# A change to a kernel

A Trainium2 kernel in raw Bass. Each change is traced through the code before it is run; then its result is given, and at the end why.

## The inputs

From the reference program:

~~~python
D_MODEL = 1024
BATCH = 1
SEQ = 512
DEPTH = 2
DEC_BATCH = 8
DEC_SEQ = 1
PAST_LEN = 1024
PAGE_SIZE = 128
HEAD_DIM = 64
ROT_DIM = HEAD_DIM // 4
ROPE_THETA = 500000.0
ATTN_SCALE = HEAD_DIM ** -0.5
A_HEADS = 12
A_KV_HEADS = 4
IDX_HEADS = 8
IDX_DIM = 64
IDX_SCALE = (IDX_HEADS * IDX_DIM) ** -0.5
TOPK_MAX = 256
B_GROUPS = ((128, 1), (512, 4), (2048, 16))
B_HEADS = 4
MEM_LEN = 256
MEM_HEADS = 4
D_FF = 2816
EPS = 1e-6
Q_BLOCK = 128
N_A = (DEPTH + 1) // 2
N_B = DEPTH // 2
A_IN = (A_HEADS + 2 * A_KV_HEADS + MEM_HEADS) * HEAD_DIM + IDX_HEADS * IDX_DIM + IDX_DIM + IDX_HEADS
A_OUT = (A_HEADS + MEM_HEADS) * HEAD_DIM
B_IN = (len(B_GROUPS) * 3 * B_HEADS + MEM_HEADS) * HEAD_DIM
B_OUT = (B_HEADS + MEM_HEADS) * HEAD_DIM
kernel_name = 'dsa_dilated_hybrid_decoder_step'
~~~

The reference program's inputs, by name, type and shape:

~~~text
x_prompt: float32 [1, 512, 1024]
x_sample: float32 [8, 1, 1024]
cache_kv_a: float32 [1, 80, 128, 2, 4, 64]
cache_kidx_a: float32 [1, 80, 128, 64]
state_kv_b1: float32 [1, 8, 128, 2, 4, 64]
state_kv_b2: float32 [1, 8, 512, 2, 4, 64]
state_kv_b3: float32 [1, 8, 1024, 2, 4, 64]
cache_mem_kv: float32 [2, 8, 256, 2, 4, 64]
page_table: int32 [8, 8]
mem_prompt: float32 [1, 256, 1024]
ffn_norm: float32 [2, 2, 1024]
w_ffn_in: float32 [2, 2, 1024, 5632]
w_ffn_out: float32 [2, 2, 2816, 1024]
mix_norm: float32 [2, 1024]
mem_norm: float32 [2, 1024]
w_mem_kv: float32 [2, 1024, 512]
w_in_a: float32 [1, 1024, 2120]
w_out_a: float32 [1, 1024, 1024]
w_in_b: float32 [1, 1024, 2560]
w_out_b: float32 [1, 512, 1024]
final_norm: float32 [1024]
~~~

## The kernel

This version passes the check below. Parts that the changes do not touch are left out, as marked.

~~~python
from contextlib import ExitStack
import concourse.bass as bass
from concourse import mybir
F32 = mybir.dt.float32
F32R = mybir.dt.float32r
I32 = mybir.dt.int32
ALU = mybir.AluOpType
ACT = mybir.ActivationFunctionType
AX_X = mybir.AxisListType.X
P = 128
D = 1024
KT = D // P
SEQ, NSAMP = 512, 8
T = SEQ + NSAMP
# ... lines 15 to 20 left out
MEM = 256
# ... lines 22 to 29 left out
CH = 2048
# ... lines 31 to 50 left out
    for what, kind, layer in (("key", "idx", 0), ("key", "mem", 0), ("key", "a", 0), ("value", "mem", 0),
                              ("value", "a", 0), ("key", "mem", 1), ("key", "b", 1), ("value", "mem", 1),
                              ("value", "b", 1)):
# ... lines 54 to 69 left out
def pairs_mem(first_out):
    return [dict(kind="mem", blk=blk, tile=tile, cols=MEM, kv=2 * tile, out=first_out + tile)
# ... lines 72 to 74 left out
def build(nc, ins, outs):
    plan, n_chunks = chunk_plan()
    with ExitStack() as ctx:
        def sb(name, shape, dt=F32):
            return ctx.enter_context(nc.sbuf_tensor(name, shape, dt))
        def sem(name):
            return ctx.enter_context(nc.semaphore(name))
        arena_at = (nc.sbuf_base + 31) // 32 * 32
        arena = sb("arena", [P, (2 * KT + 24) * T + 4 * CH])
        def placed(name, shape, dt, at):
            return nc.alloc_sbuf_tensor_at(name, shape, dt, offset=arena_at + 4 * at)
        y = sb("y", [P, KT, T])
        X_AT, ACT_AT, W_AT = 0, 2 * KT * T, (2 * KT + 24) * T
        xh = placed("xh", [P, KT, T], F32R, X_AT)
        xl = placed("xl", [P, KT, T], F32R, X_AT + KT * T)
        acth = placed("acth", [P, 12, T], F32R, ACT_AT)
        actl = placed("actl", [P, 12, T], F32R, ACT_AT + 12 * T)
        raw = sb("raw", [P, 2, CH])
        wh = placed("wh", [P, 2, CH], F32R, W_AT)
        wl = placed("wl", [P, 2, CH], F32R, W_AT + 2 * CH)
        tg = sb("tg", [P, 2, T])
        tu = sb("tu", [P, 2, T])
# ... lines 97 to 100 left out
        memk = sb("memk", [P, 2, 2, MEM])
        memv = sb("memv", [P, 2, 2, MEM])
        gains = sb("gains", [P, 9, KT])
        cosf = sb("cosf", [P, T])
        sinf = sb("sinf", [P, T])
        ident = sb("ident", [P, P])
        ones = sb("ones", [P, P])
        causal = sb("causal", [P, P])
        small = sb("small", [P, 64 + 64 + 96 + 8 + 32])
# ... lines 110 to 126 left out
        ring = sb("ring", [P, 2, CH])
        ring_w = placed("ring_w", [P, 4, CH], F32, W_AT)
        pages = sb("pages", [1, NSAMP * NPAGE], I32)
        epsb = sb("epsb", [P, 1])
        e8, selm, offb = small[0:8, 0:64], small[0:64, 64:72], small[0:32, 232:256]
# ... lines 132 to 134 left out
        tiles = placed("tiles", [P, 16, T], F32, ACT_AT)
        VALUES_AT = ACT_AT + 16 * T
        a_tiles = [tiles[:, i, :] for i in range(16)]
        a_v = placed("a_v", [P, NBLK, 256], F32, VALUES_AT)
        a_vs = placed("a_vs", [8, 256], F32, VALUES_AT + 3584)
        a_maskb = placed("a_maskb", [P, 1152], F32, VALUES_AT + 1280)
        a_sc = placed("a_sc", [P, 1152], F32, VALUES_AT + 2432)
        b_tiles = a_tiles[:14]
        b_v = placed("b_v", [P, 3, NBLK, 256], F32, VALUES_AT)
        b_vs = placed("b_vs", [8, 3, 256], F32, VALUES_AT + 3072)
# ... lines 145 to 147 left out
        pbuf = placed("pbuf", [P, 2 * KT * T], F32, X_AT)
        ptb = placed("ptb", [P, 2, 512], F32, X_AT + 3072)
        oinv = tg[:, :, 2 * P:3 * P]
        diag = tg[:, :, 0:2 * P].rearrange("p s (h q) -> p s h q", h=2)
        ot = placed("ot", [P, KT, T], F32, X_AT + KT * T)
# ... lines 153 to 156 left out
        qa = qblk[:, 0:512]
        arow, mrow = work, tu[:, 0, 0:MEM]
        arowt = qblk[:, 512:1536].rearrange("p (i r) -> p i r", r=P)
        mrowt = tu[:, 1, 0:256].rearrange("p (i r) -> p i r", r=P)
        arown = grp[0:NSAMP, :]
        rows_out = work[:, 0:1024].rearrange("p (n c) -> p n c", c=256)
        OUT_AT = [96, 0]
        mraw = placed("mraw", [P, KT, MEM], F32, ACT_AT)
        mh = [placed("mh0", [P, KT, MEM], F32R, ACT_AT + 2048),
# ... lines 166 to 172 stand in the diff
        ps = ctx.enter_context(nc.psum_tensor("ps", [P, 8, 512], F32))
        psf = ps[:, :, :].rearrange("p b c -> p (b c)")
        def halves(x):
# ... lines 176 to 182 stand in the diff
        w_head = sem("w_head"); w_rest = sem("w_rest"); w_used = sem("w_used")
        x_head = sem("x_head"); x_rest = sem("x_rest"); sq_ready = sem("sq_ready"); ssum_done = sem("ssum_done")
        rms_ready = sem("rms_ready"); rms_read = sem("rms_read"); tok_read = sem("tok_read")
        rstd_ready = sem("rstd_ready"); rtok_ready = sem("rtok_ready")
        gate_ready = sem("gate_ready"); up_ready = sem("up_ready")
        silu_ready = sem("silu_ready"); hid_ready = sem("hid_ready")
        act_head = sem("act_head"); act_rest = sem("act_rest"); y_added = sem("y_added")
        m_head = sem("m_head"); m_rest = sem("m_rest"); m_sq = sem("m_sq"); m_sum = sem("m_sum")
        m_rms = sem("m_rms"); m_sqrt = sem("m_sqrt"); m_rstd = sem("m_rstd"); m_first = sem("m_first")
        mkv_done = sem("mkv_done")
        t_ready = sem("t_ready"); raw_ready = sem("raw_ready"); swapped = [sem("swapped0"), sem("swapped1")]; swap_zeroed = sem("swap_zeroed")
        sin_ready = sem("sin_ready"); cos_ready = sem("cos_ready"); roped = sem("roped")
        v_ready = sem("v_ready"); v_done = sem("v_done"); out_first = sem("out_first")
        iw_ready = sem("iw_ready"); iw_done = sem("iw_done")
        ix_ready = sem("ix_ready"); ix_relu = sem("ix_relu"); ix_added = sem("ix_added")
        chain_done = sem("chain_done"); mask_ready = sem("mask_ready")
        sought = sem("sought"); sample_masked = sem("sample_masked")
        rows_scored = sem("rows_scored"); rows_masked = sem("rows_masked"); rows_exp = sem("rows_exp")
        rows_turned = sem("rows_turned"); rows_copied = sem("rows_copied"); rows_inverse = sem("rows_inverse")
        rows_back = sem("rows_back"); rows_stored = sem("rows_stored")
        six_relu = sem("six_relu"); six_sum = sem("six_sum"); six_done = sem("six_done")
        q_zeroed = sem("q_zeroed"); q_placed = sem("q_placed")
        r_loaded = [sem(f"r_loaded{i}") for i in range(SLOTS)]
        r_used = sem("r_used")
        s_ready = sem("s_ready"); s_masked = sem("s_masked"); nmax_ready = sem("nmax_ready")
        exp_ready = sem("exp_ready"); den_ready = sem("den_ready"); p_ready = sem("p_ready")
        pt_ready = sem("pt_ready"); pt_copied = sem("pt_copied"); pv_done = sem("pv_done"); o_stored = sem("o_stored")
        o_ready = sem("o_ready"); o_scale = sem("o_scale")
        ot_head = sem("ot_head"); ot_rest = sem("ot_rest")
        v_moved = sem("v_moved")
        bmask_loaded = [sem("bmask_loaded0"), sem("bmask_loaded1")]
        out_written = sem("out_written"); fin_ready = sem("fin_ready"); copied = sem("copied")
# ... lines 215 to 263 left out
        def slot(i):
            return ring[:, i, :] if i < 2 else ring_w[:, i - 2, :]
# ... lines 266 to 290 left out
        def page_number(eng, at, src):
            return eng.value_load(pages[0:1, at:at + 1], min_val=0, max_val=ins[src].shape[0] - 1)
        def page_numbers(eng, it):
            return [page_number(eng, it["first"] * NPAGE + k, "kpool") for k in range(NPAGE)]
        def load_pages(eng, it, numbers):
            src = "kpool" if it["what"] == "key" else "vpool"
            for k, page in enumerate(numbers):
                eng.dma_start(slot(it["slot"])[:, k * 256:(k + 1) * 256],
                              ins[src][bass.ds(page, 1)].rearrange("a p c -> (a p) c")).then_inc(r_loaded[it["slot"]], 16)
# ... lines 300 to 309 stand in the diff
            for t, src in ((cosf, "cos"), (sinf, "sin"), (causal, "causal")):
                sp.dma_start(t[:, :], ins[src]).then_inc(rope_loaded, 16)
            sp.dma_start(pages[:, :], ins["pages"]).then_inc(pages_loaded, 16)
            def load(n, src):
                sp.wait_ge(w_head, n - 1)
                sp.wait_ge(w_rest, n - 1)
                sp.dma_start(raw[:, n % 2, 0:src.shape[1]], src).then_inc(w_loaded[n % 2], 16)
            def load_loop(n0, src, first, count, cols):
                with sp.Fori(0, count // 2) as i:
                    for b in range(2):
                        sp.wait_ge(w_head, 2 * i + (n0 + b - 1))
                        sp.wait_ge(w_rest, 2 * i + (n0 + b - 1))
                        sp.dma_start(raw[:, (n0 + b) % 2, 0:cols],
                                     src[bass.ds(2 * i + (first + b), 1)].rearrange("a p c -> (a p) c"))\
                            .then_inc(w_loaded[(n0 + b) % 2], 16)
            def ffn_loads(f):
                n = plan[f"ffn{f}"]
                for h in range(2):
                    count = HALF_TILES[h]
                    load_loop(n, ins["w_ffn_in"], f * FT + h * HALF_TILES[0], count, CH)
                    if f == 0:
                        for m in range(KT):
                            load(n + count + m, ins[f"w_ffn_out{h}"][m])
                            index_pages(h * KT + m)
                    else:
                        load_loop(n + count, ins[f"w_ffn_out{h}"], f * KT, KT, count * P)
                    n += count + KT
            def swaps(M, i):
                for t in (2 * i - 4, 2 * i - 3):
# ... lines 339 to 341 left out
                    sp.wait_ge(raw_ready, M["tile0"] + t + 1)
                    sp.wait_ge(swap_zeroed, M["layer"] + 1)
                    if k >= 2:
                        sp.wait_ge(roped, k - 1)
                    for h in (0, HD):
                        for to, at in ((h, h + HD // 8), (h + HD // 8, h)):
                            sp.dma_start(tu[to:to + HD // 8, k % 2, :], M["tiles"][t][at:at + HD // 8, :])\
                              .then_inc(swapped[k % 2], 16)
            kept = {}
            def ring_loads(kind, what, layer):
                for it in items:
                    if (it["kind"], it["what"], it["layer"]) != (kind, what, layer):
                        continue
                    if kind == "a":
                        numbers = kept[it["first"]] if it["first"] in kept else page_numbers(sp, it)
                    if it["after"] is not None:
                        sp.wait_ge(r_used, it["after"] + 1)
                    if it["slot"] >= 2:
                        sp.wait_ge(w_used, mixers[layer]["out_chunk"])
                    if kind == "a":
                        load_pages(sp, it, numbers)
                    else:
                        src = ins[f"{kind}_{what}"] if kind == "b" else ins[f"mem_{what}"][layer]
                        sp.dma_start(slot(it["slot"])[:, 0:src.shape[2]], src[it["first"] // ITEMS[kind][0]])\
                            .then_inc(r_loaded[it["slot"]], 16)
            def index_pages(part):
                b, k0 = part // 2, part % 2 * (NPAGE // 2)
                numbers = [page_number(sp, b * NPAGE + k0 + k, "kidx") for k in range(NPAGE // 2)]
                for k, page in enumerate(numbers):
                    at = (b % 4 // 2 * NPAGE + k0 + k) * P
                    sp.dma_start(ring[64 * (b % 2):64 * (b % 2) + 64, b // 4, at:at + P],
                                 ins["kidx"][bass.ds(page, 1)].rearrange("a p c -> (a p) c")).then_inc(r_loaded[b // 4], 16)
            load(2, ins["w_mem"][2])
            load(3, ins["w_mem"][3])
            sp.wait_ge(pages_loaded, 16)
            ffn_loads(0)
            for i in range(9):
                load(plan["in_a"] + i, ins["w_in_a"][i])
                swaps(mixers[0], i)
            for i in range(2):
                load(plan["out_a"] + i, ins["w_out_a"][i])
            ring_loads("mem", "key", 0)
            for it in items_of("a", "key", 0)[0:KEPT]:
                kept[it["first"]] = page_numbers(sp, it)
# ... lines 386 to 388 left out
            load(plan["out_a"] + 2, ins["w_out_a"][2])
            load(plan["out_a"] + 3, ins["w_out_a"][3])
# ... lines 391 to 393 left out
            for i in range(10):
                load(plan["in_b"] + i, ins["w_in_b"][i])
                swaps(mixers[1], i)
            for i in range(2):
                load(plan["out_b"] + i, ins["w_out_b"][i])
            def values_moved(g):
                for blk in range(NBLK):
                    sp.wait_ge(v_done, mixers[1]["v0"] + 5 * g + blk + 1)
                    for r in range(4):
                        sp.dma_start(b_v[32 * blk:32 * blk + 32, g, r, :], b_nat[g][r:P:4, blk, :]).then_inc(v_moved, 16)
            values_moved(1)
            for r in range(2):
                sp.dma_start(b_mask[r], ins["mask_b"][r]).then_inc(bmask_loaded[r], 16)
# ... lines 407 to 411 left out
            for r in range(2, 4):
                sp.wait_ge(s_masked, 2 * (first_b + 2 * (r - 1)))
                sp.dma_start(b_mask[r % 2], ins["mask_b"][r]).then_inc(bmask_loaded[r % 2], 16)
            ffn_loads(3)
            for m in range(KT):
                sp.wait_ge(fin_ready, m + 1)
                sp.dma_start(outs["y"][:, m, :], y[:, m, :]).then_inc(out_written, 16)
            sp.wait_ge(out_written, 16 * (2 + 4 + 3 + KT))
            sp.wait_ge(copied, 16 * 3 * NSAMP)
        @block.tensor
        def _(pe):
# ... lines 423 to 425 left out
            def product(out, heads, rests, xheads, xrests, nk, before=None):
                for kt in range(nk):
                    if before is not None:
                        before(kt)
                    for i, (w, x) in enumerate(((heads, xheads), (heads, xrests), (rests, xheads))):
                        for o, moving in zip(out, x(kt)):
                            mm = pe.matmul(o, w(kt), moving, start=(kt == 0 and i == 0),
                                           stop=(kt == nk - 1 and i == 2))
                return mm
            def by_halves(buf):
                return lambda kt: [buf[:, kt, h * TH:(h + 1) * TH] for h in range(2)]
            def tile_of(buf, slot, t, width=2):
                return lambda kt: buf[:, slot, (kt * width + t) * P:(kt * width + t + 1) * P]
            def two_banks(b):
                return [ps[:, b + h, 0:TH] for h in range(2)]
            def rms(norm, bank, tok_bank=None):
                pe.wait_ge(ssum_done, KT * (norm + 1))
                for h in range(2):
                    mm = pe.matmul(ps[:, bank + h, 0:TH], ones[:, :], ssum[:, h * TH:(h + 1) * TH], start=True, stop=True)
                if tok_bank is not None:
                    for g in range(2):
                        for tb in range(5 - g):
                            cols, c = tokens(tb, g), rtok_col(tb, g)
                            mm = pe.matmul(ps[0:(NSAMP if tb == 4 else P), tok_bank, c:c + 1], ssum[:, cols],
                                           ones[:, 0:1], start=True, stop=True)
                mm.then_inc(rms_ready, 1)
# ... lines 452 to 458 stand in the diff
                                       stop=True)
                    mm.then_inc(m_rms, 1)
                for layer in range(2):
                    def m_ready(kt, layer=layer):
                        pe.wait_ge(m_head, KT * layer + kt + 1)
                        pe.wait_ge(m_rest, KT * layer + kt + 1)
                    for part in range(2):
                        n = 2 * layer + part
# ... lines 467 to 485 stand in the diff
            def ffn(f):
                n, g, acc, norm = plan[f"ffn{f}"], FT * f, FFN_ACC[f], FFN_NORM[f]
                for h in range(2):
                    count = HALF_TILES[h]
                    def in_chunk(n_, slot, s, gates=None):
                        chunk_ready(n_)
                        for t in range(2):
                            mm = product(two_banks(4 * s + 2 * t), tile_of(wh, slot, t), tile_of(wl, slot, t),
                                         by_halves(xh), by_halves(xl), KT, gates if t == 0 else None)
# ... lines 495 to 499 left out
                    def x_ready(kt):
                        pe.wait_ge(x_head, KT * norm + kt + 1)
# ... lines 502 to 519 left out
                    def out_chunk(n_, slot, b, gates=None):
                        chunk_ready(n_)
                        product(two_banks(4 * b), tile_of(wh, slot, 0, 1), tile_of(wl, slot, 0, 1), by_halves(acth),
# ... lines 523 to 536 left out
            def tiles_in(M, first, last):
                norm, T0 = M["norm"], M["tile0"]
                def x_ready(kt):
                    pe.wait_ge(x_head, KT * norm + kt + 1)
                    pe.wait_ge(x_rest, KT * norm + kt + 1)
                for t in range(first, last):
                    if t < last:
# ... lines 544 to 553 left out
                        mm = product(two_banks(2 * (t % 3)), tile_of(wh, n % 2, t % 2), tile_of(wl, n % 2, t % 2),
                                     by_halves(xh), by_halves(xl), KT, x_ready if t == 0 else None)
                        if M["layer"] == 0 and 0 <= t - SEEK_TILE < len(SHIFTS):
                            pe.wait_ge(sought, t - SEEK_TILE + 1)
                            mm = pe.matmul(ps[:, 2 * (t % 3), SEEK_COL:SEEK_COL + 1], grp[:, :], passed, start=True,
# ... lines 559 to 565 left out
            def values_in(M):
                pe.wait_ge(raw_ready, M["tile0"] + M["ntiles"])
                for i, (g, tb) in enumerate(M["v_units"]):
# ... lines 569 to 575 left out
                    product([ps[0:rows, 2 * (i % 3), 0:256]], lambda kt: xh[:, kt, tokens(tb, 0)],
                            lambda kt: xl[:, kt, tokens(tb, 0)], lambda kt: [wh[:, n % 2, kt * 256:(kt + 1) * 256]],
                            lambda kt: [wl[:, n % 2, kt * 256:(kt + 1) * 256]], KT).then_inc(done, 1)
# ... lines 579 to 658 left out
            def rows_step(what):
# ... lines 660 to 695 left out
                else:
                    pe.wait_ge(rows_copied, 2)
                    pe.transpose(scored[0:NSAMP, 0:P], arow[:, PAST:COLS_A], ident[:, :]).then_inc(rows_turned, 1)
# ... lines 699 to 708 left out
            def rows_step_b(what):
# ... lines 710 to 738 left out
                elif what == "turn_mem_b":
                    pe.wait_ge(rows_exp, 3)
                    for i in range(2):
                        mm = pe.transpose(turned[:, i * P:(i + 1) * P], mrow[:, i * P:(i + 1) * P], ident[:, :])
                    mm.then_inc(rows_turned, 1)
                else:
                    pe.wait_ge(rows_exp, 4)
                    pe.wait_ge(rows_copied, 4)
                    for i, w in enumerate(KEYS_B):
                        pe.transpose(scored[0:w, i * P:(i + 1) * P], brow[:, i * P:i * P + w], ident[:, :])
                    for i in range(3):
                        at = sum(KEYS_B) + NSAMP * i
                        mm = pe.transpose(turned[0:NSAMP, i * P:(i + 1) * P], brow[:, at:at + NSAMP], ident[:, :])
# ... lines 752 to 783 left out
            def rows_finish():
                for n in range(4):
                    for p in range(2):
                        at = 1024 * (1 - n // 2) + 512 * p + 240 * (n % 2)
                        mm = pe.transpose(psf[:, at:at + P], rows_out[:, n, p * P:(p + 1) * P], ident[:, :])
                mm.then_inc(rows_back, 1)
            def indexer():
                pe.wait_ge(raw_ready, 6)
                pe.wait_ge(roped, 5)
                for tb in range(NBLK):
                    mm = pe.transpose(ps[:, 4, tb * 8:tb * 8 + 8], a_tiles[5][0:8, tb * P:(tb + 1) * P], ident[0:8, 0:8])
                mm = pe.matmul(ps[0:64, 5, 0:8], e8, a_tiles[5][0:8, SEQ:T], start=True, stop=True)
                mm.then_inc(iw_ready, 1)
                k = 0
                for blk in range(1, NBLK):
                    for h in range(8):
# ... lines 800 to 802 left out
                        pe.matmul(ps[:, k % 4, 0:(blk + 1) * P], a_tiles[h // 2][rows, blk * P:(blk + 1) * P],
# ... lines 804 to 808 left out
                for pair in range(NSAMP // 2):
# ... lines 810 to 812 left out
                    for j, keys in enumerate((slot(it["slot"])[:, o:o + 512], slot(it["slot"])[:, o + 512:o + PAST],
                                              a_tiles[4][:, SEQ:T])):
                        mm = pe.matmul(ps[0:64, j, 0:keys.shape[1]], stat, keys, start=(pair == 0), stop=(pair == 3))
# ... lines 816 to 818 left out
                for j, (at, w) in enumerate(((0, 512), (512, 512), (PAST, NSAMP))):
                    mm = pe.matmul(ps[:, 4 + j, 0:w], iws[:, :], work[0:64, at:at + w], start=True, stop=True)
                mm.then_inc(six_sum, 1)
                pe.wait_ge(six_done, 3)
            def tiles_out(M):
# ... lines 824 to 826 left out
                    pe.wait_ge(ot_rest, M["ot0"] + kt + 1)
                pe.wait_ge(rows_stored, M["layer"] + 1)
                for m in range(KT):
                    n = M["out_chunk"] + m // per
                    if m % per == 0:
                        chunk_ready(n)
                    if m >= 2:
                        pe.wait_ge(y_added, acc + m - 1)
                    done, _ = out_done(M, m)
# ... lines 836 to 842 stand in the diff
            pe.wait_ge(rope_loaded, 16 * 3)
            tiles_in(A, 0, 6)
            indexer()
            tiles_in(A, 6, 16)
            values_in(A)
            attend(0, pairs[0])
            rows_finish()
            tiles_out(A)
            ffn(1)
# ... lines 852 to 863 left out
        def _(act):
            def split(n, i=None):
                more = 0 if i is None else i
                act.wait_ge(w_loaded[n % 2], 16 * more + 16 * (n // 2 + 1))
                if n >= 2:
                    act.wait_ge(w_used, 2 * more + (n - 1))
                act.activation(wh[:, n % 2, :], raw[:, n % 2, :], ACT.Copy).then_inc(w_head, 1)
            copies = [0]
            def copy_state(count):
                for _ in range(count):
# ... lines 874 to 876 left out
                    act.dma_start(outs[f"state{which}"][b], ins[f"state{which}"][b]).then_inc(copied, 16)
                    copies[0] += 1
            def prepare(norm, m, acc=None, i=None, last=False):
                at = m if i is None else 2 * i + m
                more = 0 if i is None else 2 * i
                if acc is not None:
                    act.wait_ge(y_added, more + (acc + m + 1))
                if norm > 0 or m >= 2:
                    act.wait_ge(ssum_done, more + (KT * norm + m - 1))
                tile = y[:, m, :] if i is None else y[:, bass.ds(at, 1), :].rearrange("p a t -> p (a t)")
                act.activation(tu[:, m % 2, :], tile, ACT.Square).then_inc(sq_ready, 1)
                if not last:
                    gain = gains[:, norm, m:m + 1] if i is None else gains[:, norm, bass.ds(at, 1)]
                    to = xh[:, m, :] if i is None else xh[:, bass.ds(at, 1), :].rearrange("p a t -> p (a t)")
                    act.activation(to, tile, ACT.Identity, scale=gain).then_inc(x_head, 1)
            def root(norm, bank, tok_bank=None):
                act.wait_ge(rms_ready, norm + 1)
                act.activation(halves(rstd[:, :]), bank2(bank), ACT.Sqrt, bias=epsb[:, 0:1], scale=1.0 / D)\
                   .then_inc(rms_read, 1)
                if tok_bank is not None:
                    for r, cols in ((P, slice(0, 4)), (NSAMP, slice(4, 5)), (P, slice(5, 9))):
                        a = act.activation(rtok[0:r, cols], ps[0:r, tok_bank, cols], ACT.Sqrt, bias=epsb[0:r, 0:1],
                                           scale=1.0 / D)
                    a.then_inc(tok_read, 1)
            def memory_keys_values():
                def heads(layer):
# ... lines 903 to 927 stand in the diff
            def ffn(f):
                n, g, acc, norm = plan[f"ffn{f}"], FT * f, FFN_ACC[f], FFN_NORM[f]
                for h in range(2):
                    count = HALF_TILES[h]
                    def in_tile(b, i):
                        act.wait_ge(gate_ready, 2 * i + (g + b + 1))
                        act.activation(tg[:, b, :], tg[:, b, :], ACT.Silu).then_inc(silu_ready, 1)
                        act.wait_ge(hid_ready, 2 * i + (g + b + 1))
                        act.activation(acth[:, bass.ds(2 * i + b, 1), :].rearrange("p a t -> p (a t)"), tg[:, b, :],
                                       ACT.Copy).then_inc(act_head, 1)
                        split(n + b + 2, i)
# ... lines 939 to 947 left out
                    if h == 0:
                        with act.Fori(0, KT // 2) as i:
                            for b in range(2):
                                split(n + b + 2, i)
                    elif f < 3:
                        with act.Fori(0, KT // 2) as i:
                            for b in range(2):
                                prepare(norm_after(f), b, acc, i)
                                split(n + b + 2, i)
                    else:
                        for m in range(KT):
                            prepare(6, m, acc, last=True)
                            if m < KT - 2:
                                split(n + m + 2)
                    n += KT
                    acc += KT
            def tiles_in(M, first, last):
                for t in range(first, last):
                    if t == 0:
                        root(M["norm"], 6, 4)
                    if t % 2 == 1 and M["chunk"] + t // 2 + 2 < M["out_chunk"]:
                        split(M["chunk"] + t // 2 + 2)
            def values_in(M):
                for i, (g, tb) in enumerate(M["v_units"]):
# ... lines 972 to 977 left out
                    act.activation(to, ps[0:rows, 2 * (i % 3), 0:256], ACT.Copy, scale=rtok[0:rows, col:col + 1])\
                       .then_inc(v_done, 1)
                    if tb == 4 and M["chunk"] + M["ntiles"] // 2 + g + 2 < M["out_chunk"]:
                        split(M["chunk"] + M["ntiles"] // 2 + g + 2)
# ... lines 982 to 988 left out
                for to, src in stores:
                    act.dma_start(to, src).then_inc(out_written, 16)
            def exponent(q):
                act.wait_ge(nmax_ready, q["u"] + 1)
                for h in range(2):
                    p, col = pbuf[:, q["p_at"][h]:q["p_at"][h] + q["cols"]], 2 * (q["u"] % 4) + h
                    act.activation(p, p, ACT.Exp, bias=stats[:, 1, col:col + 1], scale=SCALE,
                                   accum_out=stats[:, 2, col:col + 1]).then_inc(exp_ready, 1)
            def copy_turned(q):
                for g, tiles_of in q["groups"]:
# ... lines 999 to 1002 left out
                    act.activation(ptb[:, g % 2, 0:w], ps[:, 4 + g % 2, 0:w], ACT.Copy).then_inc(pt_copied, 1)
# ... lines 1004 to 1028 left out
            def rows_step(k):
# ... lines 1030 to 1046 left out
                elif k == 19:
                    act.wait_ge(rows_turned, 3)
                    act.activation(arown[:, :], ps[0:NSAMP, 2, 0:P], ACT.Copy).then_inc(rows_copied, 1)
# ... lines 1050 to 1072 left out
            def weight_head(layer, c):
                n = mixers[layer]["out_chunk"] + c
                act.wait_ge(r_used, last_in_place(layer, n) + 1)
                split(n)
            def rows_step_b(k):
                if k == 2:
                    act.wait_ge(rows_masked, 3)
                    act.activation(mrow[:, :], mrow[:, :], ACT.Exp, bias=rs[:, 2:3], scale=SCALE, accum_out=rs[:, 3:4])\
# ... lines 1081 to 1085 left out
                elif k == 5:
                    act.wait_ge(rows_masked, 4)
                    act.activation(brow, brow, ACT.Exp, bias=rs[:, 6:7], scale=SCALE, accum_out=rs[:, 7:8])\
# ... lines 1089 to 1095 left out
            def tiles_out(M):
                for m in range(KT):
                    prepare(M["norm"] + 1, m, M["acc"])
                    if (m + 1) % out_tiles_per_chunk(M) == 0:
                        split(M["out_chunk"] + m // out_tiles_per_chunk(M) + 2)
# ... lines 1101 to 1127 left out
        def _(dve):
            def split(n, i=None):
                more = 0 if i is None else 2 * i
                dve.wait_ge(w_head, more + (n + 1))
                dve.tensor_tensor(wl[:, n % 2, :], raw[:, n % 2, :], wh[:, n % 2, :].bitcast(F32), ALU.subtract)\
                   .then_inc(w_rest, 1)
            def prepare(norm, m, i=None):
                more = 0 if i is None else 2 * i
                dve.wait_ge(x_head, more + (KT * norm + m + 1))
                if i is None:
                    tile, gain, head, rest = y[:, m, :], gains[:, norm, m:m + 1], xh[:, m, :], xl[:, m, :]
                else:
                    at = bass.ds(2 * i + m, 1)
                    tile, head, rest = (v[:, at, :].rearrange("p a t -> p (a t)") for v in (y, xh, xl))
                    gain = gains[:, norm, at]
                dve.scalar_tensor_tensor(rest, tile, gain, head.bitcast(F32), ALU.mult, ALU.subtract)\
                   .then_inc(x_rest, 1)
# ... lines 1145 to 1152 left out
            def add_out(scale, m, acc, done, count, i=None):
# ... lines 1154 to 1158 left out
                dve.scalar_tensor_tensor(halves(tile), bank2(4 * (m % 2)), scale, halves(tile), ALU.mult, ALU.add)\
                   .then_inc(y_added, 1)
            def memory_keys_values():
                dve.memset(ones[:, :], 1.0).then_inc(ones_set, 1)
                def rests(layer):
                    for kt in range(KT):
                        dve.wait_ge(m_head, KT * layer + kt + 1)
                        dve.scalar_tensor_tensor(ml[layer][:, kt, :], mraw[:, kt, :], gains[:, 7 + layer, kt:kt + 1],
                                                 mh[layer][:, kt, :].bitcast(F32), ALU.mult, ALU.subtract)\
                           .then_inc(m_rest, 1)
                def take(n):
# ... lines 1170 to 1206 stand in the diff
                    count = HALF_TILES[h]
                    def in_tile(b, i, first=False):
                        more = 2 * i
                        dve.wait_ge(w_used, more + (n + b + 1))
                        if not first:
                            dve.wait_ge(act_rest, more + (g + b - 1))
                            dve.wait_ge(hid_ready, more + (g + b - 1))
                        dve.tensor_tensor(halves(tg[:, b, :]), bank2(4 * b), halves(rstd[:, :]), ALU.mult)\
                           .then_inc(gate_ready, 1)
                        dve.tensor_tensor(halves(tu[:, b, :]), bank2(4 * b + 2), halves(rstd[:, :]), ALU.mult)\
# ... lines 1217 to 1219 left out
                        dve.tensor_tensor(tg[:, b, :], tg[:, b, :], tu[:, b, :], ALU.mult).then_inc(hid_ready, 1)
                        split(n + b + 2, i)
# ... lines 1222 to 1233 left out
                    if h == 0 or f < 3:
                        def out_tile(b, i):
                            add_out(0.5, b, acc, w_used, n + b + 1, i)
                            if h == 1:
                                prepare([1, 3, 4][f], b, i)
                            split(n + b + 2, i)
# ... lines 1240 to 1245 left out
                    else:
                        for m in range(KT):
                            add_out(0.5, m, acc, w_used, n + m + 1)
                            if m < KT - 2:
                                split(n + m + 2)
                    n += KT
                    acc += KT
            def tiles_in(M, first, last):
                def rotated(t):
                    k = M["rope0"] + M["roped"].index(t)
                    dve.wait_ge(swapped[k % 2], 64 * (k // 2 + 1))
                    dve.tensor_tensor(tu[:, k % 2, :], tu[:, k % 2, :], sinf[:, :], ALU.mult).then_inc(sin_ready, 1)
                for t in range(first, last + 1):
# ... lines 1259 to 1261 left out
                    if t < last:
                        done, count = tile_done(M, t)
                        dve.wait_ge(done, count)
                        if M["layer"] == 0 and 0 <= t - SEEK_TILE < len(SHIFTS):
                            seek_digit(t - SEEK_TILE, ps[:, 2 * (t % 3), SEEK_COL:SEEK_COL + 1])
# ... lines 1267 to 1275 left out
                    if t < last and t % 2 == 1 and M["chunk"] + t // 2 + 2 < M["out_chunk"]:
                        split(M["chunk"] + t // 2 + 2)
                    if M["layer"] == 0 and t > 6:
                        search_steps(2)
            def values_in(M):
                for i, (g, tb) in enumerate(M["v_units"]):
                    if tb == 4 and M["chunk"] + M["ntiles"] // 2 + g + 2 < M["out_chunk"]:
                        split(M["chunk"] + M["ntiles"] // 2 + g + 2)
# ... lines 1284 to 1293 left out
            def place_block(k):
# ... lines 1295 to 1304 left out
                else:
                    to = qmem if kind == "mem" else qblk
                    for t in range(2 if kind == "mem" else 6):
                        src = (a_tiles[mixers[layer]["mem_q"] + t]) if kind == "mem" else b_tiles[t]
                        for half, parts in enumerate((lo, hi)):
                            dve.tensor_copy(spread(to, parts, t * NSAMP * ROWS_4 + 2 * (t % 2) + half, ROWS_4 + 4),
                                            src[parts, SEQ:T]).then_inc(q_placed, 1)
            def attend(us, extra=None, step=None):
                def masked(q):
# ... lines 1314 to 1329 left out
                    for h in range(2):
                        out = pbuf[:, q["p_at"][h]:q["p_at"][h] + w]
                        src = psf[:, q["s_at"][h]:q["s_at"][h] + w]
                        most = stats[:, 0, col + h:col + h + 1]
                        if q["kind"] == "mem":
                            dve.tensor_scalar(out, src, 1.0, TAKEN, ALU.mult, ALU.max, accum_out=most).then_inc(s_masked, 1)
                        else:
                            dve.tensor_tensor_reduce(out, src, mask, 1.0, NEG, ALU.add, ALU.max, most).then_inc(s_masked, 1)
# ... lines 1338 to 1463 left out
            def chain(ins):
                ins.then_inc(chain_done, 1)
# ... lines 1466 to 1535 left out
            def select(which):
# ... lines 1537 to 1550 left out
                if which < 4:
                    dve.tensor_scalar(out, out, -1.0, -NEG, ALU.add, ALU.mult).then_inc(mask_ready, 1)
# ... lines 1553 to 1570 left out
            def indexer():
# ... lines 1572 to 1585 left out
                for blk in range(1, NBLK):
                    sc = a_sc[:, SC0[blk]:SC0[blk] + (blk + 1) * P]
                    for h in range(8):
# ... lines 1589 to 1592 left out
                        else:
                            dve.wait_ge(ix_added, k)
                            dve.scalar_tensor_tensor(sc, r, w, sc, ALU.mult, ALU.add).then_inc(ix_added, 1)
# ... lines 1596 to 1601 left out
                dve.tensor_tensor_reduce(tk[:, 1, 0:8], ps[:, 6, 0:8], mine[:, :], 1.0, 0.0, ALU.mult, ALU.add,
# ... lines 1603 to 1611 left out
            def tiles_out(M):
                nk = M["out_kt"]
                for m in range(KT):
# ... lines 1615 to 1618 left out
                    prepare(M["norm"] + 1, m)
                    if (m + 1) % out_tiles_per_chunk(M) == 0:
                        split(M["out_chunk"] + m // out_tiles_per_chunk(M) + 2)
# ... lines 1622 to 1625 left out
            dve.wait_ge(rope_loaded, 16 * 3)
# ... lines 1627 to 1634 left out
            split(A["out_chunk"] + 1)
# ... lines 1636 to 1646 left out
            split(B["out_chunk"] + 1)
# ... lines 1648 to 1651 left out
            for m in range(KT):
                dve.scalar_tensor_tensor(y[:, m, :], y[:, m, :], gains[:, 6, m:m + 1], rstd[:, :], ALU.mult, ALU.mult)\
                   .then_inc(fin_ready, 1)
        @block.gpsimd
        def _(pool):
            def zero(k, buf):
                pool.memset(buf[:, :], 0.0).then_inc(q_zeroed, 1)
            def sum_squares(norm, first, last, i=None):
                for m in range(first, last):
                    more = 0 if i is None else 2 * i
                    pool.wait_ge(sq_ready, more + (KT * norm + m + 1))
                    if m == 0 and i is None:
                        pool.tensor_copy(ssum[:, :], tu[:, 0, :]).then_inc(ssum_done, 1)
                    else:
                        pool.wait_ge(ssum_done, more + (KT * norm + m))
                        pool.tensor_tensor(ssum[:, :], ssum[:, :], tu[:, m % 2, :], ALU.add).then_inc(ssum_done, 1)
# ... lines 1668 to 1682 left out
            def ropes(M):
                pool.wait_ge(ssum_done, KT * (M["norm"] + 1))
                pool.memset(tu[:, :, :], 0.0).then_inc(swap_zeroed, 1)
                for j, t in enumerate(M["roped"]):
# ... lines 1687 to 1690 left out
                    pool.wait_ge(cos_ready, k + 1)
                    pool.wait_ge(sin_ready, k + 1)
                    pool.tensor_tensor(tile, tile, tu[:, k % 2, :], ALU.add).then_inc(roped, 1)
            def diagonals(us):
                for q in us:
                    u = q["u"]
                    pool.wait_ge(den_ready, u + 1)
                    if u >= 2:
                        pool.wait_ge(o_ready, u - 1)
                    for h in range(2):
# ... lines 1701 to 1707 stand in the diff
            pool.wait_ge(rms_ready, 2)
            zero("idx", qmem)
            pool.wait_ge(rope_loaded, 16 * 3)
            ropes(A)
            pool.wait_ge(r_used, 2)
            zero("mem_a", qmem)
            diagonals(pairs[0])
            sum_squares(2, 0, KT)
            ffn(1)
# ... lines 1717 to 1724 left out
def kernel(x_prompt, x_sample, cache_kv_a, cache_kidx_a, state_kv_b1, state_kv_b2, state_kv_b3, cache_mem_kv,
# ... lines 1726 to 1743 left out
    a["gains"] = np.ascontiguousarray(np.stack([np.asarray(g).reshape(KT, P) for g in norms]).transpose(2, 0, 1))
# ... lines 1745 to 1802 left out
    a["cos"], a["sin"], a["rot"], a["ident"] = cos, sin, rot, np.eye(P, dtype=f32)
    a["eps"] = np.full((P, 1), EPS, f32)
    a["causal"] = np.where(np.arange(P)[None, :] <= np.arange(P)[:, None], 0.0, NEG).astype(f32)
    small = np.zeros((P, 264), f32)
    for b in range(NSAMP):
        small[0:8, b * 8:b * 8 + 8] = np.eye(8)
# ... lines 1809 to 1829 left out
    ins = {k: nc.dram_tensor(f"in_{k}", v.shape, mybir.dt.from_np(v.dtype), kind="ExternalInput").ap() for k, v in a.items()}
# ... lines 1831 to 1853 left out
~~~

## The check

Each version is built for the chip and then run in the instruction-level simulator with its race detector on. The run must end, and the outputs must be finite and agree with the reference within bounds. A version can fail by a data race, a semaphore race, a deadlock, NaN or inf, wrong values, a read of memory that it has not written, or a refusal by the build. The simulator fills memory that was never written with NaN and refuses most reads of bytes that still belong to an earlier tile.

## Change 1, to the kernel above

~~~diff
--- before.py
+++ after.py
@@ -166,7 +166,7 @@
               placed("mh1", [P, KT, MEM], F32R, ACT_AT + 8720)]
         ml = [placed("ml0", [P, KT, MEM], F32R, ACT_AT + 4096),
               placed("ml1", [P, KT, MEM], F32R, ACT_AT + 6144)]
-        msq = placed("msq", [P, KT, MEM], F32, ACT_AT + 6144)
+        msq = placed("msq", [P, KT, MEM], F32, ACT_AT + 10768)
         msum = placed("msum", [P, MEM], F32, ACT_AT + 8192)
         mrstd = placed("mrstd", [P, MEM], F32, ACT_AT + 8448)
         mrtok = placed("mrtok", [P, 2], F32, ACT_AT + 8704)
@@ -176,7 +176,7 @@
             return x.rearrange("p (h t) -> p h t", h=2)
         def bank2(b):
             return ps[:, b:b + 2, 0:TH]
-        const_loaded = sem("const_loaded"); rope_loaded = sem("rope_loaded")
+        const_loaded = sem("const_loaded"); gains_loaded = sem("gains_loaded"); rope_loaded = sem("rope_loaded")
         y_loaded = sem("y_loaded"); mem_loaded = sem("mem_loaded")
         pages_loaded = sem("pages_loaded"); ones_set = sem("ones_set")
         w_loaded = [sem("w_loaded0"), sem("w_loaded1")]
@@ -300,10 +300,10 @@
         block = ctx.enter_context(nc.Block())
         @block.sync
         def _(sp):
+            sp.dma_start(gains[:, :, :], ins["gains"]).then_inc(gains_loaded, 16)
             sp.dma_start(raw[:, 0, :], ins["w_mem"][0]).then_inc(w_loaded[0], 16)
             sp.dma_start(mraw[:, :, :], ins["mem_x"]).then_inc(mem_loaded, 16)
-            for t, src in ((gains[:, :, :], "gains"), (ident[:, :], "ident"), (small[:, :], "small"),
-                           (epsb[:, :], "eps")):
+            for t, src in ((epsb[:, :], "eps"), (ident[:, :], "ident"), (small[:, :], "small")):
                 sp.dma_start(t, ins[src]).then_inc(const_loaded, 16)
             sp.dma_start(raw[:, 1, :], ins["w_mem"][1]).then_inc(w_loaded[1], 16)
             sp.dma_start(y[:, :, :], ins["x"]).then_inc(y_loaded, 16)
@@ -452,7 +452,7 @@
             def memory_keys_values():
                 def memory_rms():
                     pe.wait_ge(ones_set, 1)
-                    pe.wait_ge(m_sum, 1)
+                    pe.wait_ge(m_sum, KT - 1)
                     pe.matmul(ps[:, 6, 0:MEM], ones[:, :], msum[:, :], start=True, stop=True)
                     for tb in range(2):
                         mm = pe.matmul(ps[:, 7, tb:tb + 1], msum[:, tb * P:(tb + 1) * P], ones[:, 0:1], start=True,
@@ -467,19 +467,18 @@
                         chunk_ready(n)
                         for t in range(2):
                             unit = 2 * n + t
-                            if unit >= 4:
-                                pe.wait_ge(mkv_done, unit - 3)
                             if part == 0:
-                                mm = product([ps[:, unit % 4, 0:MEM]], tile_of(wh, n % 2, t), tile_of(wl, n % 2, t),
+                                mm = product([ps[:, unit % 4, layer * MEM:(layer + 1) * MEM]], tile_of(wh, n % 2, t), tile_of(wl, n % 2, t),
                                              lambda kt: [mh[layer][:, kt, :]], lambda kt: [ml[layer][:, kt, :]], KT,
                                              m_ready if t == 0 else None)
                             else:
-                                mm = product([ps[:, unit % 4, 0:MEM]], lambda kt: mh[layer][:, kt, t * P:(t + 1) * P],
+                                mm = product([ps[:, unit % 4, layer * MEM:(layer + 1) * MEM]],
+                                             lambda kt: mh[layer][:, kt, t * P:(t + 1) * P],
                                              lambda kt: ml[layer][:, kt, t * P:(t + 1) * P],
                                              lambda kt: [wh[:, n % 2, kt * 256:(kt + 1) * 256]],
                                              lambda kt: [wl[:, n % 2, kt * 256:(kt + 1) * 256]], KT)
                             mm.then_inc(w_used if t else m_first, 1)
-                            if unit == 0:
+                            if unit == 3:
                                 memory_rms()
                 pe.wait_ge(mkv_done, 8)
                 pe.wait_ge(m_sqrt, 2)
@@ -836,7 +835,7 @@
                     product(two_banks(4 * (m % 2)), tile_of(wh, n % 2, m % per, per), tile_of(wl, n % 2, m % per, per),
                             by_halves(acth), by_halves(actl), nk, o_split if m == 0 else None)\
                         .then_inc(done, 1)
-            pe.wait_ge(const_loaded, 16 * 4)
+            pe.wait_ge(const_loaded, 16 * 3)
             memory_keys_values()
             ffn(0)
             A, B = mixers
@@ -903,25 +902,38 @@
                     for kt in range(KT):
                         act.activation(mh[layer][:, kt, :], mraw[:, kt, :], ACT.Identity,
                                        scale=gains[:, 7 + layer, kt:kt + 1]).then_inc(m_head, 1)
+                def x_head_of(m):
+                    act.activation(xh[:, m, :], y[:, m, :], ACT.Identity, scale=gains[:, 0, m:m + 1]).then_inc(x_head, 1)
+                def x_square(m):
+                    if m >= 2:
+                        act.wait_ge(ssum_done, m - 1)
+                    act.activation(tu[:, m % 2, :], y[:, m, :], ACT.Square).then_inc(sq_ready, 1)
                 split(0)
                 act.wait_ge(mem_loaded, 16)
-                act.wait_ge(const_loaded, 64)
+                act.wait_ge(gains_loaded, 16)
                 heads(0)
+                split(1)
                 act.activation(msq[:, :, :], mraw[:, :, :], ACT.Square).then_inc(m_sq, 1)
-                split(1)
                 heads(1)
+                split(2)
+                act.wait_ge(y_loaded, 16)
+                for m in range(2):
+                    x_head_of(m)
+                split(3)
+                act.wait_ge(const_loaded, 48)
                 act.wait_ge(m_rms, 1)
                 act.activation(mrstd[:, :], ps[:, 6, 0:MEM], ACT.Sqrt, bias=epsb[:, 0:1], scale=1.0 / D).then_inc(m_sqrt, 1)
                 act.activation(mrtok[:, :], ps[:, 7, 0:2], ACT.Sqrt, bias=epsb[:, 0:1], scale=1.0 / D).then_inc(m_sqrt, 1)
-                split(2)
-                act.wait_ge(y_loaded, 16)
-                for m in range(4):
-                    prepare(0, m)
-                split(3)
-                for m in range(4, KT):
-                    prepare(0, m)
+                for m in range(2):
+                    x_square(m)
+                for m in range(2, KT):
+                    x_head_of(m)
                 split(4)
+                for m in range(2, 5):
+                    x_square(m)
                 split(5)
+                for m in range(5, KT):
+                    x_square(m)
                 act.wait_ge(mkv_done, 8)
                 act.dma_start(outs["memk"], memk[:, :, :, :]).then_inc(out_written, 16)
                 act.dma_start(outs["memv"], memv[:, :, :, :]).then_inc(out_written, 16)
@@ -1170,37 +1182,35 @@
                     layer, part = n // 2, n % 2
                     for t in range(2):
                         dve.wait_ge(w_used if t else m_first, n + 1)
-                        bank = ps[:, (2 * n + t) % 4, 0:MEM]
+                        bank = ps[:, (2 * n + t) % 4, layer * MEM:(layer + 1) * MEM]
                         if part == 0:
                             dve.tensor_tensor(memk[:, layer, t, :], bank, mrstd[:, :], ALU.mult).then_inc(mkv_done, 1)
                         else:
                             dve.tensor_scalar(memv[:, layer, t, :], bank, mrtok[:, t:t + 1], None, ALU.mult)\
                                .then_inc(mkv_done, 1)
                 split(0)
-                dve.wait_ge(const_loaded, 16 * 4)
+                dve.wait_ge(gains_loaded, 16)
                 dve.wait_ge(mem_loaded, 16)
                 rests(0)
-                dve.wait_ge(m_sq, 1)
-                dve.tensor_reduce(msum[:, :], msq[:, :, :].rearrange("p k t -> p t k"), AX_X, ALU.add).then_inc(m_sum, 1)
                 split(1)
-                dve.wait_ge(m_sum, 1)
                 rests(1)
+                split(2)
+                for m in range(2):
+                    prepare(0, m)
+                split(3)
                 dve.wait_ge(m_sqrt, 2)
                 dve.reciprocal(mrstd[:, :], mrstd[:, :]).then_inc(m_rstd, 1)
                 dve.reciprocal(mrtok[:, :], mrtok[:, :]).then_inc(m_rstd, 1)
                 dve.wait_ge(m_rstd, 2)
                 take(0)
-                split(2)
-                for m in range(4):
-                    prepare(0, m)
                 take(1)
-                split(3)
-                for m in range(4, KT):
-                    prepare(0, m)
                 take(2)
                 split(4)
                 take(3)
+                for m in range(2, KT):
+                    prepare(0, m)
                 split(5)
+                dve.wait_ge(const_loaded, 16 * 3)
             def ffn(f):
                 n, g, acc, norm = plan[f"ffn{f}"], FT * f, FFN_ACC[f], FFN_NORM[f]
                 for h in range(2):
@@ -1701,7 +1711,14 @@
                         col = 2 * (u % 4) + h
                         d = pool.tensor_scalar(diag[:, u % 2, h, :], ident[:, :], stats[:, 3, col:col + 1], None, ALU.mult)
                     d.then_inc(p_ready, 1)
+            def memory_sum():
+                pool.wait_ge(m_sq, 1)
+                pool.tensor_tensor(msum[:, :], msq[:, 0, :], msq[:, 1, :], ALU.add).then_inc(m_sum, 1)
+                for kt in range(2, KT):
+                    pool.wait_ge(m_sum, kt - 1)
+                    pool.tensor_tensor(msum[:, :], msum[:, :], msq[:, kt, :], ALU.add).then_inc(m_sum, 1)
             A, B = mixers
+            memory_sum()
             sum_squares(0, 0, KT)
             ffn(0)
             zero("a", qblk)
~~~

### Trace

1. The hunks, in order.
- msq moves from ACT_AT+6144 to ACT_AT+10768 words.
- New semaphore gains_loaded.
- SP: gains load first on gains_loaded; const_loaded now counts 3 DMAs (48).
- PE memory_rms: waits for m_sum at KT-1 = 7, and runs after unit 3 instead of unit 0.
- PE products: output columns layer*256 to layer*256+256 of bank unit%4; the mkv_done wait for unit >= 4 is removed.
- PE: const_loaded 16*3.
- ACT: x_head_of and x_square replace prepare(0, m); splits, squares and roots are reordered.
- DVE: take reads the layer's columns; the tensor_reduce is removed; splits, prepares and takes are reordered.
- Pool: memory_sum, seven adds into msum, before sum_squares(0, ...).

2. The new address of msq. T = 520 and KT = 8, so ACT_AT = 2*8*520 = 8320 and W_AT = 40*520 = 20800. The region after ACT_AT therefore holds 12480 words before W_AT. Offsets from ACT_AT: mraw 0 to 2048, mh0 to 4096, ml0 to 6144, ml1 6144 to 8192, msum to 8448, mrstd to 8704, mrtok to 8706, mh1 8720 to 10768. msq is `[P, KT, MEM]`, 2048 words, so it spans 10768 to 12816. Is 12816 within 12480? No: it passes the end by 336 words. In arena words, msq covers 19088 to 21136, and `wh = placed("wh", [P, 2, CH], F32R, W_AT)` begins at 20800. Words 0 to 335 of wh slot 0 are the tail of msq: the last 80 columns of kt = 6 (kt 6 spans offsets 12304 to 12560) and all of kt = 7. The arena has 28992 words, so nothing is out of bounds; it is an alias.

3. Who uses wh slot 0 at that time? ACT `split(0)` writes `wh[:, 0, :]` and increments w_head to 1. DVE `split(0)` waits for w_head 1 and reads it. PE chunk 0 reads it as the stationary operand of units 0 and 1, after m_head and m_rest; w_used reaches 1 at the end of unit 1.
ACT then waits for mem_loaded and gains_loaded, runs heads(0), then split(1), which for n = 1 has no w_used wait, only w_loaded[1] at 16. Next comes `act.activation(msq[:, :, :], mraw[:, :, :], ACT.Square)`. Does anything before it wait on PE or DVE? The waits are w_loaded[0], mem_loaded, gains_loaded and w_loaded[1], all raised by SP's loads. SP issues `raw[:, 1, :]` without waiting for any consumer. So nothing orders the msq write after PE's chunk 0 reads, nor after DVE's read in split(0). Both pairs are unordered on every schedule. In values, a write landing before unit 0 would also put squares where weights belong.

4. The opposite side of the alias. Pool memory_sum reads msq[:, 6, :] and msq[:, 7, :]. ACT split(2) overwrites wh[:, 0, :] after w_loaded[0] at 32 and w_used >= 1, which is PE's chunk 0 only. No wait there names m_sum, so Pool's last two adds are unordered with split(2) as well. That is a second unordered pair.

5. The PSUM banks, with the mkv_done wait gone. Unit 4 (layer 1, part 0, t = 0) writes bank 0, columns 256:512; DVE take(0) reads bank 0, columns 0:256 for unit 0. Are the two ordered? PE order is units 0 to 3, memory_rms, then unit 4, which needs chunk_ready(2) (its body is not printed; presumably w_head and w_rest at 3) and m_head, m_rest from 9 up. DVE issues rests(1) and split(2) before `dve.wait_ge(m_sqrt, 2)` and take(0), so all that unit 4 needs from DVE precedes take(0). On the ACT side split(2) precedes the roots. Nothing printed makes unit 4 wait for mkv_done. PE may write bank 0 while DVE reads it, on the same quadrants. The Trainium skill (PSUM — Partial Sum Buffer) states that such a pair collides even at disjoint columns. Are the accumulation bits harmed? Unit 4's start=True clears bits over the whole bank but not data, and unit 0's group is complete by then, so that point is harmless. The same exposure holds for units 5 to 7 on banks 1 to 3.

6. The memory_rms banks. It writes banks 6 and 7; the products use banks 0 to 3. ACT reads banks 6 and 7 after m_rms, which increments on the last matmul, and PE's matmuls complete in order. No conflict there.

7. memory_sum on Pool. First add: m_sum 1. kt = 2 waits for 1, kt = 4 waits for 3, kt = 7 waits for 6 and raises 7. PE waits for KT-1 = 7. Operands are SBUF F32, legal for Pool. Each add on msum is separated by a semaphore wait. The counts agree.

8. Does the new order deadlock?
- PE units 0 to 3 need split(0), split(1), rests(0): all available.
- memory_rms needs ones_set and m_sum 7, which need only m_sq.
- ACT split(2) waits for w_used 1 and split(3) for w_used 2; PE delivers both before m_rms is needed.
- ACT x_square(2) waits for ssum_done 1; Pool reaches sum_squares after memory_sum. x_square(7) waits for ssum_done 6.
- ACT split(4) waits for w_used 3, chunk 2, which needs DVE split(2); already issued. split(5) waits for 4, chunk 3, which needs DVE split(3), issued before DVE waits for m_sqrt.
- DVE split(4) waits for w_head 5, issued by ACT without needing a take. DVE's late prepares wait for x_head 3 to 8, issued before ACT split(4).
- take(3) raises mkv_done to 8, releasing PE and ACT.
No cycle appears.

9. Constants. gains is read by ACT and DVE after gains_loaded 16, and by ACT's x_head_of later in the same stream. epsb is read after const_loaded 48. PE waits for 48 before using ident or small. x_head_of reads y after y_loaded 16; DVE prepare follows via x_head. No unwritten read shows among the printed lines.

10. Weighing. Ranked by what is met first: the msq write over wh[:, 0, 0:336], unordered with DVE's and PE's reads of chunk 0, is certain on every schedule. Next come Pool's read against split(2), and PE's unit 4 against take(0) in bank 0. All are unordered accesses to the same memory. Wrong values would follow from the overwritten weights, but the race detector should speak during the run, before outputs are compared. The forecast is a data race.

Verdict before the run: it fails with a data race (chance of passing: 3 in 100).

### Result

The version failed with a data race.

~~~text
RaceCondition: Single-core race (core 0)
WRITE(msq_71) without proper synchronization with prior op READ(wh_53) which is DVE instruction #2, but this WRITE is only synchronized with DVE instructions through #0.
Prior Instruction I-15292 : DVE TensorTensor wait:S[w_head]>=1 out=[dt.float32r@wl_54_set:[[4096, 128], [1, 2048]]] in=[dt.float32@raw_set:[[4096, 128], [1, 2048]], dt.float32@wh_53_set:[[4096, 128], [1, 2048]]] op=AluOpType.subtract  update:S[w_rest]++1
Current Instruction I-13608 : ACT Activation out=[dt.float32@msq_71_set:[[2048, 128], [1, 2048]]] in=[dt.float32@mraw_66_set:[[2048, 128], [1, 2048]], 0, 1, 0] func=ActivationFunctionType.Square  update:S[m_sq]++1
~~~

## Trying a fix

Steps 3 and 4 found this: ACT's I-13608 squares into msq_71 while DVE's I-15292 (#2, split(0)) may still read wh_53; only #0 is ordered. Tiles 2 to 5 of xh hold msq safely. Step 5's shared banks need six banks and a wait.

~~~diff
--- before.py
+++ after.py
@@ -167,5 +167,5 @@
         ml = [placed("ml0", [P, KT, MEM], F32R, ACT_AT + 4096),
               placed("ml1", [P, KT, MEM], F32R, ACT_AT + 6144)]
-        msq = placed("msq", [P, KT, MEM], F32, ACT_AT + 10768)
+        msq = placed("msq", [P, KT, MEM], F32, X_AT + 2 * T)
         msum = placed("msum", [P, MEM], F32, ACT_AT + 8192)
         mrstd = placed("mrstd", [P, MEM], F32, ACT_AT + 8448)
@@ -468,10 +468,12 @@
                         for t in range(2):
                             unit = 2 * n + t
+                            if unit >= 6:
+                                pe.wait_ge(mkv_done, unit - 5)
                             if part == 0:
-                                mm = product([ps[:, unit % 4, layer * MEM:(layer + 1) * MEM]], tile_of(wh, n % 2, t), tile_of(wl, n % 2, t),
+                                mm = product([ps[:, unit % 6, layer * MEM:(layer + 1) * MEM]], tile_of(wh, n % 2, t), tile_of(wl, n % 2, t),
                                              lambda kt: [mh[layer][:, kt, :]], lambda kt: [ml[layer][:, kt, :]], KT,
                                              m_ready if t == 0 else None)
                             else:
-                                mm = product([ps[:, unit % 4, layer * MEM:(layer + 1) * MEM]],
+                                mm = product([ps[:, unit % 6, layer * MEM:(layer + 1) * MEM]],
                                              lambda kt: mh[layer][:, kt, t * P:(t + 1) * P],
                                              lambda kt: ml[layer][:, kt, t * P:(t + 1) * P],
@@ -1183,5 +1185,5 @@
                     for t in range(2):
                         dve.wait_ge(w_used if t else m_first, n + 1)
-                        bank = ps[:, (2 * n + t) % 4, layer * MEM:(layer + 1) * MEM]
+                        bank = ps[:, (2 * n + t) % 6, layer * MEM:(layer + 1) * MEM]
                         if part == 0:
                             dve.tensor_tensor(memk[:, layer, t, :], bank, mrstd[:, :], ALU.mult).then_inc(mkv_done, 1)
~~~

msq now spans words 1040 to 3088, inside xh tiles 2 to 5. ACT writes those only after m_rms, which follows Pool's seventh m_sum. Units 4 and 5 take banks 4 and 5; units 6 and 7 wait for the first two mkv_done, which need no PE work after units 0 to 3 and memory_rms, so no cycle forms. A left-out wait on const_loaded or a left-out early use of the X region remains a risk, likely small. Chance of passing: 86 in 100.

The patched version passed the check.

The run confirms that the patched version passes, though it was not run on a chip. The new `msq` offset cures the reported race. The bank hunk had no run of its own. "need six banks and a wait" is too strong: four banks with the old `mkv_done` wait would also keep the accesses apart. For units 6 and 7 the patch puts back part of the wait that change 1 removed. The reported pair, ACT's square against DVE's read in `split(0)`, was found in step 3; step 4 names a different pair. The `const_loaded` risk was a guess at left-out lines.

## Why change 1 failed

In the kernel before the change `msq` ended at `ACT_AT + 8192`, clear of `wh`. It shared `ml1`, and `dve.wait_ge(m_sum, 1)` guarded that. At `ACT_AT + 10768` its last 336 words lie in slot 0 of `wh`, and no wait orders ACT's square after the reads of that slot by DVE and PE.

The Trainium skill (Trainium Architecture — The Big Picture) states that the engines run in parallel and synchronize only through semaphores. A chip is exposed too: squares can replace chunk 0 weights before PE reads them, depending on timing (not run).

The trace in hindsight. The forecast was right. Steps 2 and 3 decided it, and both hold.

Step 5 leaned on the left-out body of `chunk_ready` ("presumably"). Its second fault, unit 4 against take(0) in bank 0, is not settled by either result. The patched version lacks it: units 4 and 5 have banks 4 and 5, and units 6 and 7 wait for `mkv_done` at 1 and 2 before they reuse banks 0 and 1. Step 4's pair, Pool's sum against `split(2)`, is also absent there, since `msq` has left `wh`. Neither pair was reported.

To carry over. When a buffer is moved to a hand-computed offset in a shared arena, add its full size to the offset and compare the end with the next region's start; for any overlap, check that the new write is ordered after every earlier access to those bytes, and that any later write there is ordered after the moved buffer's last read.
